# A change to a kernel

A Trainium2 kernel in raw Bass. Each change is traced through the code before it is run; then its result is given, and at the end why.

## The inputs

From the reference program:

~~~python
D_MODEL = 1024
BATCH = 1
SEQ = 256
DEPTH = 2
A_QK_DIM = 64
A_V_DIM = 2 * A_QK_DIM
A_WIDTH = D_MODEL // 2
A_HEADS = A_WIDTH // A_V_DIM
Q_BLOCK = 128
ROPE_THETA = 10000.0
POOL_WINDOWS = (2, 4, 8, 16)
B_WIDTH = D_MODEL // 2
POOL_GROUP = B_WIDTH // len(POOL_WINDOWS)
AB_IN = 3 * A_WIDTH + B_WIDTH
C_DIM = 128
C_HEADS = D_MODEL // C_DIM
C_IN = 4 * D_MODEL
CHUNK = 64
D_FF = ((8 * D_MODEL // 3 + 255) // 256) * 256
ALPHA = (2 * DEPTH) ** 0.25
BETA = (8 * DEPTH) ** -0.25
LN_EPS = 1e-5
N_AB = (DEPTH + 1) // 2
N_C = DEPTH // 2
kernel_name = "diffattn_pool_hgrn2_macaron_deepnorm"
_drawn_inputs = setup_inputs
def setup_inputs(seed: int = 0) -> dict:
    key = jax.random.key(seed)
    ks = jax.random.split(key, 20)
    def n(k, shape, s):
        return jax.random.normal(k, shape, jnp.float32) * s
    x = n(ks[0], (BATCH, SEQ, D_MODEL), 1.0)
    offsets = jax.random.randint(ks[1], (BATCH, 1), 0, 4096, dtype=jnp.int32)
    positions = offsets + jnp.arange(SEQ, dtype=jnp.int32)[None, :]
    return {
        "x": x,
        "positions": positions,
        "ln_gain": 1.0 + n(ks[2], (DEPTH, 3, D_MODEL), 0.05),
        "ln_bias": n(ks[3], (DEPTH, 3, D_MODEL), 0.02),
        "ffn1_w_in": n(ks[4], (DEPTH, D_MODEL, 2 * D_FF), D_MODEL ** -0.5),
        "ffn1_w_out": n(ks[5], (DEPTH, D_FF, D_MODEL), BETA * D_FF ** -0.5),
        "ffn2_w_in": n(ks[6], (DEPTH, D_MODEL, 2 * D_FF), D_MODEL ** -0.5),
        "ffn2_w_out": n(ks[7], (DEPTH, D_FF, D_MODEL), BETA * D_FF ** -0.5),
        "ab_w_in": n(ks[8], (N_AB, D_MODEL, AB_IN), D_MODEL ** -0.5),
        "ab_w_o": n(ks[9], (N_AB, A_WIDTH + B_WIDTH, D_MODEL), BETA * (A_WIDTH + B_WIDTH) ** -0.5),
        "diff_lambda": n(ks[10], (N_AB, 4, A_QK_DIM), 0.1),
        "diff_subln": 1.0 + n(ks[11], (N_AB, A_V_DIM), 0.05),
        "pool_w": n(ks[12], (N_AB, len(POOL_WINDOWS), POOL_GROUP, POOL_GROUP), POOL_GROUP ** -0.5),
        "pool_scale": 1.0 + n(ks[13], (N_AB, B_WIDTH), 0.1),
        "c_w_in": n(ks[14], (N_C, D_MODEL, C_IN), D_MODEL ** -0.5),
        "c_w_o": n(ks[15], (N_C, D_MODEL, D_MODEL), BETA * D_MODEL ** -0.5),
        "c_norm": 1.0 + n(ks[16], (N_C, C_DIM), 0.05),
        "hgrn_gamma": n(ks[17], (DEPTH, D_MODEL), 0.1),
    }
def setup_inputs(seed=0):
    import zlib
    import numpy as np
    out = dict(_drawn_inputs(seed))
    spreads = {}
    factors = {'diff_subln': 5.021, 'pool_scale': 2.676, 'c_norm': 5.266, 'hgrn_gamma': 8.0}
    for name, (base, spread) in spreads.items():
        noise = np.random.default_rng([zlib.crc32(name.encode()), seed]).standard_normal(out[name].shape)
        drawn = base * np.exp(spread * noise) if base else spread * noise
        out[name] = __import__('jax').numpy.asarray(drawn.astype(out[name].dtype))
    for name, factor in factors.items():
        out[name] = (out[name] * factor).astype(out[name].dtype)
    return out
~~~

## The kernel

This version passes the check below. Parts that the changes do not touch are left out, as marked.

~~~python
from contextlib import ExitStack
import concourse.bass as bass
from concourse import mybir
ALU = mybir.AluOpType
ACT = mybir.ActivationFunctionType
AX = mybir.AxisListType
F32 = mybir.dt.float32
F32R = mybir.dt.float32r
I32 = mybir.dt.int32
U8 = mybir.dt.uint8
P = 128
D = 1024
SEQ = 256
# ... lines 14 to 16 left out
FC = 256
NC = D_FF // FC
# ... lines 19 to 24 left out
UNIT = 2048
RAW = 3
RING = 6
PIECES = 4
# ... lines 29 to 41 left out
C_ID = 0
C_CAUSAL = C_ID + P
# ... lines 44 to 49 left out
def build(nc, x, positions, ln_gain, ln_bias, ffn1_w_in, ffn1_w_out, ffn2_w_in, ffn2_w_out, ab_w_in, ab_w_o,
          diff_lambda, diff_subln, pool_w, pool_scale, c_w_in, c_w_o, c_norm, hgrn_gamma, consts, out):
    with ExitStack() as ctx:
        def sb(name, shape, dt=F32):
            return ctx.enter_context(nc.sbuf_tensor(name, shape, dt))
        def sem(name):
            return ctx.enter_context(nc.semaphore(name))
        raw = sb("raw", [P, RAW, UNIT])
        w_hi = sb("w_hi", [P, RING, UNIT], F32R)
        w_lo = sb("w_lo", [P, RING, UNIT], F32R)
        x_tok = sb("x_tok", [P, TT, D])
        xT_both = sb("xT", [P, KB, 2, SEQ], F32R)
        xT_hi, xT_lo = xT_both[:, :, 0], xT_both[:, :, 1]
        hT_hi = sb("hT_hi", [P, 2, 512], F32R)
        hT_lo = sb("hT_lo", [P, 2, 512], F32R)
        ffn_tok = sb("ffn_tok", [P, 2, TT, FC])
# ... lines 66 to 68 left out
        ident = sb("ident", [P, P])
# ... lines 70 to 77 left out
        sm_max = sb("sm_max", [P, TT, 2, 2])
        sm_sum = sb("sm_sum", [P, TT, 2, HEADS_A])
        sm_fac = sb("sm_fac", [P, TT, 4])
        eps_sum = sb("eps_sum", [P, TT, HEADS_A])
        pos_f = sb("pos_f", [P, TT])
        ssq = sb("ssq", [P, 2, 8])
        kq_own = sb("kq_own", [P, 2, TT, 2])
        pos_i = sb("pos_i", [P, TT], I32)
        psum = ctx.enter_context(nc.psum_tensor("psum", [P, 8, 512], F32))
        bank = [psum[:, i] for i in (0, 1, 4, 5, 2, 3, 6, 7)]
        pair = [psum[:, 2 * i:2 * i + 2] for i in (0, 2, 1, 3)]
        Y = [bank[0:2], bank[2:4]]
        G = bank[4:6]
        T = bank[6:8]
        U = [G, T]
        hid_T = ffn_tok[:, 1].rearrange("p j f -> p (j f)")
# ... lines 94 to 103 stand in the diff
        gate_summed, up_summed = sem("gate_summed"), sem("up_summed")
        y_done, var_ready, rstd_ready, x_ready = sem("y_done"), sem("var_ready"), sem("rstd_ready"), sem("x_ready")
        xT_done, xT_hi_ready, xT_lo_ready = sem("xT_done"), sem("xT_hi_ready"), sem("xT_lo_ready")
        dve_step, act_step, pool_step = sem("dve_step"), sem("act_step"), sem("pool_step")
        out_stored = sem("out_stored")
        S = {n: sem(n) for n in (
            "ab_tables_landed", "pool_tables_landed", "angles_ready", "sincos_ready", "lambda_products", "lambda_exps",
            "rope_done", "u_ready", "v_ready", "qkT_done", "qkT_ready",
            "scores_done", "maxima_ready", "probs_ready", "weights_ready", "weightsT_done", "weightsT_ready", "o_done",
            "eps_ready", "o_squares", "o_rms", "o_ready", "oT_done", "oT_hi", "oT_lo",
            "dT_done", "dT_ready", "poolT_done", "poolT_hi", "poolT_lo",
            "c_tables_landed", "gamma_landed", "bound_args", "bound_exps", "bound_ready",
            "qf_sigmoids", "q_ready", "f_ready", "logf_hi", "logf_lo", "val_ready", "gate_ready",
            "kqT_done", "kqT_ready", "exponents_done", "decays_ready", "factors_ready",
            "levels_done", "head_scores_ready", "klT_done", "klT_ready", "state_done", "state_ready",
            "head_done", "head_squares", "head_rms", "head_ready", "head_gated", "headT_done", "headT_hi",
# ... lines 120 to 135 left out
        FFN = {"F0": (0, ffn1_w_in, ffn1_w_out), "F1": (0, ffn2_w_in, ffn2_w_out),
               "F2": (1, ffn1_w_in, ffn1_w_out), "F3": (1, ffn2_w_in, ffn2_w_out)}
# ... lines 138 to 148 left out
        for m, name in enumerate(ORDER):
            if name in FFN:
                kinds = "AB" + "ABO" * (NC - 1) + "Y"
# ... lines 152 to 173 left out
        def x_half(h):
            return slice(h * 512, (h + 1) * 512)
# ... lines 176 to 180 left out
        def columns(parts):
            w = D // parts
            return [slice(i * w, (i + 1) * w) for i in range(parts)]
# ... lines 184 to 234 left out
        forwards, backwards = slice(None), slice(None, None, -1)
        ORDERED = ((forwards, forwards), (forwards, backwards))
        @block.sync
        def _(sp):
            def load_gate_up(n, n_static, w, kh, c):
                load_halves(n, n_static, w, kh, 2, 0, c)
            def load_halves(n, n_static, w, kh, parts, g0, c):
                sp.wait_ge(lo_ready, n - RAW + 1)
                dst = raw[:, n_static % RAW].rearrange("p (k g f) -> p k g f", k=4, g=2)
                src = w.rearrange("(k p) (g f) -> p k g f", p=P, g=parts)
                for g in range(2):
                    sp.dma_start(dst[:, :, g], src[:, 4 * kh:4 * kh + 4, g0 + g, bass.ds(c * FC, FC)]
                                 ).then_inc(raw_landed[n_static % RAW], 16)
            def load_piece(n, k, w):
                p = PIECES * n + k
                sp.dma_start(raw[:, n, k * 512:(k + 1) * 512].rearrange("p (g f) -> p g f", g=2),
                             w.rearrange("(k p) (g f) -> p k g f", p=P, g=2)[:, p % KB, :, bass.ds((p // KB) * FC, FC)]
                             ).then_inc(piece_landed[p], 16)
            def load_x(t, h):
                cs = x_half(h)
# ... lines 255 to 261 stand in the diff
                load_x(1, 1)
                for n in range(1, RAW):
                    for k in range(PIECES):
                        load_piece(n, k, w)
            def load_rows(n, n_static, w, c):
                sp.wait_ge(lo_ready, n - RAW + 1)
                for k in range(2):
                    sp.dma_start(raw[:, n_static % RAW, k * D:(k + 1) * D], w[bass.ds((2 * c + k) * P, P), :]
                                 ).then_inc(raw_landed[n_static % RAW], 16)
            for name in ORDER:
                s0 = phases[name]
                if name in FFN:
                    layer, w_in, w_out = FFN[name]
                    wi, wo = w_in[layer], w_out[layer]
                    if s0 == 0:
                        load_first(wi)
# ... lines 278 to 291 left out
                else:
                    w_in, w_out, order = ((ab_w_in[0], ab_w_o[0], AB_CHUNKS) if name == "AB"
                                          else (c_w_in[0], c_w_o[0], C_CHUNKS))
                    for j, c in enumerate(order):
                        for kh in range(2):
# ... lines 297 to 302 left out
                            for k in range(0, 4, 2):
                                sp.dma_start(
                                    raw[:, n % RAW, k * 512:(k + 2) * 512].rearrange("p (k f) -> p k f", k=2),
# ... lines 306 to 312 left out
            for t, parts in ((0, 2), (1, 4)):
                for q, cs in enumerate(columns(parts)):
# ... lines 315 to 318 left out
                    sp.dma_start(out[0, t * P:(t + 1) * P, cs], x_tok[:, t, cs]).then_inc(out_stored, 16)
            sp.wait_ge(out_stored, 16 * 6)
        @block.scalar
        def _(act):
            steps = [0]
            def step(ins):
                steps[0] += 1
                ins.then_inc(act_step, 1)
                act.wait_ge(act_step, steps[0])
            def split_hi(n, i=None):
                slot, use = n % RAW, n // RAW - 1
                if n >= N_UNITS:
                    return
                if i is None:
                    act.wait_ge(raw_landed[slot], 32 * (use + 1))
                    if n >= RING:
                        used, value, _ = used_by[n - RING]
                        act.wait_ge(used, value)
                else:
                    used, value, per_iteration = used_by[n - RING]
                    act.wait_ge(raw_landed[slot], i * (32 * RING // RAW) + 32 * (use + 1))
                    act.wait_ge(used, i * per_iteration + value)
                nc.scalar.copy(w_hi[:, n % RING], raw[:, slot]).then_inc(hi_ready, 1)
            def split_hi_piece(n, k):
# ... lines 343 to 352 stand in the diff
                    nc.scalar.copy(xT_hi[:, 4 * h:4 * h + 4, t * P:(t + 1) * P],
                                   T[h].rearrange("p (k f) -> p k f", k=4)).then_inc(xT_hi_ready, 1)
            def ffn_silu(name, t, c, g):
                act.wait_ge(chunk_done[t], c + (CHUNKS_BEFORE[name] + 1))
                nc.scalar.activation(ffn_tok[:, 0, t], g[:, 0:FC], ACT.Silu).then_inc(silu_ready, 1)
            def ffn_hidT(name, c, par):
                act.wait_ge(hidT_done, c + (SILUS[name] * N_HIDDEN_T + 1))
                nc.scalar.copy(hT_hi[:, par], T[0]).then_inc(hidT_hi, 1)
            def fold_silu(name, c, j):
                act.wait_ge(gate_summed, c * 2 + (SILUS[name] * 2 * N_FOLD + j - 3))
                nc.scalar.activation(ffn_tok[:, 0, j], ffn_tok[:, 0, j], ACT.Silu).then_inc(silu_ready, 1)
            def fold_hid_hi(name, c, par):
                act.wait_ge(hid_ready, c * 2 + (2 * SILUS[name] * NC + 2))
                nc.scalar.copy(hT_hi[:, par], hid_T).then_inc(hidT_hi, 1)
            def ffn(name, m):
                s0, hid = phases[name], 2 * SILUS[name] * NC
# ... lines 369 to 415 left out
                for t in range(TT):
# ... lines 417 to 420 left out
                    nc.scalar.copy(tile_half(hT_hi[:, 0], t), tile_half(T[0], t)).then_inc(hidT_hi, 1)
                    if t == 0:
                        split_hi(n + 3)
            def mix_ab(m):
# ... lines 425 to 433 left out
                nc.scalar.copy(v_tok[:, 0], G[0]).then_inc(S["v_ready"], 1)
# ... lines 435 to 441 left out
                nc.scalar.copy(v_tok[:, 1], G[1]).then_inc(S["v_ready"], 1)
# ... lines 443 to 456 left out
                for g in range(4):
                    act.wait_ge(S["poolT_done"], g // 2 + 1)
                    nc.scalar.activation(xT_hi[:, 4 + g], bank[4 + g // 2][:, (g % 2) * SEQ:(g % 2 + 1) * SEQ],
# ... lines 460 to 466 left out
                for t in range(TT):
                    act.wait_ge(S["oT_done"], t + 1)
                    nc.scalar.activation(xT_hi[:, 0:4, t * P:(t + 1) * P],
# ... lines 470 to 483 left out
            def dT_copy(b):
                act.wait_ge(S["dT_done"], b + 1)
                nc.scalar.copy(dT[:, 2 * b:2 * b + 2], bank[4 + b].rearrange("p (g f) -> p g f", g=2)
                               ).then_inc(S["dT_ready"], 1)
            def u_copy(t):
                act.wait_ge(chunk_done[t], CHUNKS_BEFORE["AB"] + 4)
                nc.scalar.copy(u_tok[:, t], G[t]).then_inc(S["u_ready"], 1)
            def wT_copy(it):
                t = it % 2
                act.wait_ge(S["weightsT_done"], it + 1)
                nc.scalar.copy(wT[t].rearrange("p h b f -> p (h b f)"), bank[2 * t][:, 0:2 * P * (t + 1)]
                               ).then_inc(S["weightsT_ready"], 1)
            def squares(t):
                act.wait_ge(S["o_done"], t + 1)
                for h in range(HEADS_A):
                    col = 4 * t + h
                    ins = nc.scalar.activation(arena[:, 4096 + col * P:4096 + (col + 1) * P],
                                               T[t][:, h * P:(h + 1) * P], ACT.Square,
# ... lines 502 to 619 left out
            def value(v, t, src):
                chunk_landed(C_CHUNKS.index(("v", v)), t)
                nc.scalar.copy(val[v][:, t], src).then_inc(S["val_ready"], 1)
# ... lines 623 to 630 left out
            def log_decay(g):
                par = g % 2
                act.wait_ge(S["f_ready"], 2 * g + 2)
                step(nc.scalar.activation(logf, logf, ACT.Ln))
                if g >= 2:
                    act.wait_ge(S["exponents_done"], 4 * (g - 1))
                nc.scalar.copy(hT_hi[:, par].rearrange("p (t f) -> p t f", t=TT), logf).then_inc(S["logf_hi"], 1)
            def head_kqT(hd):
# ... lines 639 to 641 left out
                nc.scalar.copy(kqT[:, hd % 2].rearrange("p a f -> p (a f)"), bank[0]).then_inc(S["kqT_ready"], 1)
# ... lines 643 to 649 left out
            def head_klT(hd):
                act.wait_ge(S["klT_done"], hd + 1)
                nc.scalar.copy(klT, bank[0][:, 0:P]).then_inc(S["klT_ready"], 1)
            def head_state(hd):
                act.wait_ge(S["state_done"], hd + 1)
                nc.scalar.copy(state, bank[0][:, 0:P]).then_inc(S["state_ready"], 1)
            def head_squares(hd):
                act.wait_ge(S["head_done"], hd + 1)
                for t in range(TT):
                    col = 2 * (hd % 2) + t
                    nc.scalar.activation(bank[1][:, (2 + t) * P:(3 + t) * P], bank[1][:, t * P:(t + 1) * P],
                                         ACT.Square, accum_out=ssq[:, 0, col:col + 1]).then_inc(S["head_squares"], 1)
            def head_norm(hd):
                act.wait_ge(S["head_rms"], hd + 1)
                for t in range(TT):
                    col = 2 * (hd % 2) + t
                    nc.scalar.activation(o_half[hd // 4][:, t, (hd % 4) * P:(hd % 4 + 1) * P],
                                         bank[1][:, t * P:(t + 1) * P], ACT.Copy, scale=ssq[:, 1, col:col + 1]
                                         ).then_inc(S["head_ready"], 1)
            def oT_split(p):
# ... lines 670 to 679 stand in the diff
            split_hi_piece(1, 0)
            first_xT_split(0, 1)
            first_xT_split(1, 1)
            for k in range(1, PIECES):
                split_hi_piece(1, k)
            for k in range(PIECES):
                split_hi_piece(2, k)
            for m, name in enumerate(ORDER):
                if name == "AB":
                    mix_ab(m)
                elif name == "C":
                    mix_c(m)
                else:
                    ffn(name, m)
            for q, cs in enumerate(columns(4)):
                if q % 2:
                    act.wait_ge(x_ready, 4 * len(ORDER) - 2 + q + 1)
                    act.dma_start(out[0, P:2 * P, cs], x_tok[:, 1, cs]).then_inc(out_stored, 16)
        @block.vector
        def _(dve):
            steps = [0]
            def step(ins):
                steps[0] += 1
                ins.then_inc(dve_step, 1)
                dve.wait_ge(dve_step, steps[0])
            def split_lo(n, i=None):
                if n >= N_UNITS:
                    return
                dve.wait_ge(hi_ready, n + 1 if i is None else i * RING + (n + 1))
                nc.vector.tensor_tensor(w_lo[:, n % RING], raw[:, n % RAW], w_hi[:, n % RING].bitcast(F32),
                                        ALU.subtract).then_inc(lo_ready, 1)
            def split_lo_piece(n, k):
                if k == PIECES - 1:
                    dve.wait_ge(hi_ready, n + 1)
                else:
                    dve.wait_ge(piece_hi, (PIECES - 1) * n + k + 1)
# ... lines 716 to 725 stand in the diff
                    dve.wait_ge(xT_hi_ready, 4 * m + 2 * t + h + 1)
                    dst = (slice(None), slice(4 * h, 4 * h + 4), slice(t * P, (t + 1) * P))
                    nc.vector.tensor_tensor(xT_lo[dst], T[h].rearrange("p (k f) -> p k f", k=4),
                                            xT_hi[dst].bitcast(F32), ALU.subtract).then_inc(xT_lo_ready, 1)
            def norm_stats(name, t):
                n, factor = NORMS[name]
                y = Y if name in FFN else Y_MIX[name]
                for h in range(2):
                    dve.wait_ge(y_done, 4 * n + 2 * t + h + 1)
                    xs = x_tok[:, t, h * 512:(h + 1) * 512]
                    step(nc.vector.scalar_tensor_tensor(out=xs, in0=y[t][h], scalar=factor, in1=xs,
                                                        op0=ALU.mult, op1=ALU.add))
                    step(nc.vector.bn_stats(stats[:, t, h], xs))
                step(nc.vector.bn_aggr(mv[:, t], stats[:, t].rearrange("p a b -> p (a b)")))
                nc.vector.tensor_scalar(veps[:, t:t + 1], mv[:, t, 1:2], 1.0, LN_EPS / ALPHA ** 2, ALU.mult, ALU.add
# ... lines 741 to 745 left out
            def norm_gain(name, t):
                n = NORMS[name][0]
                dve.wait_ge(var_ready, 2 * n + t + 1)
                dve.wait_ge(gb_landed, 32 * (n + 1))
                for h in range(2):
                    xs = x_tok[:, t, h * 512:(h + 1) * 512]
                    ins = nc.vector.scalar_tensor_tensor(out=xs, in0=xs, scalar=mv[:, t, 0:1],
                                                         in1=ln_gb[:, 0, h * 512:(h + 1) * 512],
                                                         op0=ALU.subtract, op1=ALU.mult)
                step(ins)
            def norm_scale(name, t, parts=columns(2)):
                n = NORMS[name][0]
                dve.wait_ge(rstd_ready, 2 * n + t + 1)
                for cs in parts:
                    nc.vector.scalar_tensor_tensor(out=x_tok[:, t, cs], in0=x_tok[:, t, cs], scalar=rstd[:, t:t + 1],
# ... lines 761 to 765 left out
            def ffn_hidden(name, t, g, nth, hid):
                dve.wait_ge(silu_ready, nth + (2 * SILUS[name] * NC + 1))
                nc.vector.tensor_tensor(hid, g[:, FC:2 * FC], ffn_tok[:, 0, t], ALU.mult).then_inc(hid_ready, 1)
            def ffn_hidT(name, c, par):
                dve.wait_ge(hidT_hi, c + (SILUS[name] * NH + 1))
                nc.vector.tensor_tensor(hT_lo[:, par], T[0], hT_hi[:, par].bitcast(F32),
                                        ALU.subtract).then_inc(hidT_lo, 1)
# ... lines 773 to 783 left out
            def fold_hid_lo(name, c, par):
                dve.wait_ge(hidT_hi, c + (SILUS[name] * NH + 1))
                nc.vector.tensor_tensor(hT_lo[:, par], hid_T, hT_hi[:, par].bitcast(F32),
                                        ALU.subtract).then_inc(hidT_lo, 1)
# ... lines 788 to 852 left out
            def last_hidT(name, t):
                dve.wait_ge(hidT_hi, NC + t + SILUS[name] * NH)
                nc.vector.tensor_tensor(tile_half(hT_lo[:, 0], t), tile_half(T[0], t),
                                        tile_half(hT_hi[:, 0], t).bitcast(F32), ALU.subtract).then_inc(hidT_lo, 1)
            def rope_tables():
                dve.wait_ge(S["ab_tables_landed"], 16 * 5)
                step(nc.vector.tensor_copy(pos_f[:], pos_i[:]))
                a3 = ang[:, 0].rearrange("p (t f) -> p t f", t=TT)
                for t in range(TT):
                    step(nc.vector.tensor_scalar(a3[:, t], invf, pos_f[:, t:t + 1], None, ALU.mult))
                step(nc.vector.tensor_scalar(ang[:, 1], ang[:, 0], 0.15915494309189535, ROUND, ALU.mult, ALU.add))
                step(nc.vector.tensor_scalar(ang[:, 2], ang[:, 1], ROUND, None, ALU.subtract))
                src = ang[:, 0]
                for part in (TWO_PI_1, TWO_PI_2, TWO_PI_3):
                    step(nc.vector.scalar_tensor_tensor(out=ang[:, 3], in0=ang[:, 2], scalar=-part, in1=src,
                                                        op0=ALU.mult, op1=ALU.add))
                    src = ang[:, 3]
                step(nc.vector.tensor_scalar(ang[:, 4], ang[:, 3], 3.1415925, -3.1415925, ALU.min, ALU.max))
                step(nc.vector.tensor_scalar(ang[:, 1], ang[:, 4], -1.0, None, ALU.mult))
                step(nc.vector.tensor_tensor(ang[:, 1], ang[:, 1], ang[:, 4], ALU.max))
                nc.vector.tensor_scalar(ang[:, 5], ang[:, 1], -1.0, 1.5707963267948966, ALU.mult, ALU.add
                                        ).then_inc(S["angles_ready"], 1)
                for a in range(2):
# ... lines 876 to 878 left out
                    if a == 0:
                        step(ins)
                    else:
                        ins.then_inc(S["lambda_products"], 1)
            def head_constants():
                dve.wait_ge(S["lambda_exps"], 1)
                step(nc.vector.tensor_tensor(lam[:, 4:5], lam[:, 3:4], lam[:, 2:3], ALU.subtract))
                step(nc.vector.tensor_scalar(lam[:, 5:6], lam[:, 4:5], LAMBDA_INIT, None, ALU.subtract))
                factor = (1.0 - LAMBDA_INIT) * P ** 0.5
                step(nc.vector.tensor_scalar(cols[:, 0:1], cols[:, 0:1], factor, None, ALU.mult))
            def rope(i, t):
# ... lines 890 to 901 left out
                step(ins)
                nc.vector.tensor_tensor(o[:, :, 0], o[:, :, 0], tmp[:, :, 0], ALU.subtract)
                nc.vector.tensor_tensor(o[:, :, 1], o[:, :, 1], tmp[:, :, 1], ALU.add).then_inc(S["rope_done"], 1)
            def mix_ab(m):
# ... lines 906 to 929 left out
                for g in range(4):
                    dve.wait_ge(S["poolT_hi"], 2 * (g // 2) + 2)
                    nc.vector.scalar_tensor_tensor(
                        out=xT_lo[:, 4 + g], in0=bank[4 + g // 2][:, (g % 2) * SEQ:(g % 2 + 1) * SEQ],
                        scalar=cols[:, 2 + g:3 + g], in1=xT_hi[:, 4 + g].bitcast(F32),
                        op0=ALU.mult, op1=ALU.subtract).then_inc(S["poolT_lo"], 1)
# ... lines 936 to 938 left out
                for t in range(TT):
                    dve.wait_ge(S["o_rms"], t + 1)
                    nc.vector.tensor_tensor(o_tok[:, t].rearrange("p (h f) -> p h f", h=4),
                                            T[t].rearrange("p (h f) -> p h f", h=4),
                                            ssq[:, 1, 4 * t:4 * t + 4].unsqueeze(2).to_broadcast([P, 4, P]),
                                            ALU.mult).then_inc(S["o_ready"], 1)
                for t in range(TT):
                    dve.wait_ge(S["oT_hi"], t + 1)
                    nc.vector.scalar_tensor_tensor(
                        out=xT_lo[:, 0:4, t * P:(t + 1) * P], in0=bank[2 + t].rearrange("p (h f) -> p h f", h=4),
                        scalar=cols[:, 0:1], in1=xT_hi[:, 0:4, t * P:(t + 1) * P].bitcast(F32),
                        op0=ALU.mult, op1=ALU.subtract).then_inc(S["oT_lo"], 1)
                    split_lo(s0 + AHEAD + 10 + t)
                norm("AB", 0)
            def maxima(it):
# ... lines 954 to 959 left out
                step(ins)
                nc.vector.tensor_reduce(sm_max[:, t], score[t], AX.X, ALU.max, negate=True
                                        ).then_inc(S["maxima_ready"], 1)
            def weights(it):
                hp, t = it // 2, it % 2
                hs = slice(2 * hp, 2 * hp + 2)
                dve.wait_ge(S["probs_ready"], it + 1)
                step(nc.vector.reciprocal(sm_fac[:, t, 0:2], sm_sum[:, t, 1, hs]))
                step(nc.vector.scalar_tensor_tensor(out=sm_fac[:, t, 2:4], in0=sm_fac[:, t, 0:2], scalar=lam[:, 5:6],
# ... lines 969 to 980 left out
            def layer_c_tables():
                dve.wait_ge(S["c_tables_landed"], 16)
                nc.vector.tensor_copy(decay[:].rearrange("p t n f -> p (t n) f"), stage[:, 0:TT * N_DECAY])
                step(nc.vector.tensor_copy(level_mask, stage[:, TT * N_DECAY:]))
            def lower_bound_max():
                dve.wait_ge(S["gamma_landed"], 32)
                step(nc.vector.tensor_tensor(lb_tmp, gam[:, 0], gam[:, 1], ALU.max))
            def lower_bound_arg(l):
                nc.vector.tensor_tensor(gam[:, l], gam[:, l], lb_tmp, ALU.subtract).then_inc(S["bound_args"], 1)
            def lower_bound(part):
                cs = slice(part * 256, (part + 1) * 256)
                g0, g1, total = gam[:, 0, cs], gam[:, 1, cs], lb_tmp[:, cs]
                dve.wait_ge(S["bound_exps"], 1)
                step(nc.vector.tensor_tensor(total, g0, g1, ALU.add))
                step(nc.vector.reciprocal(total, total))
                nc.vector.tensor_tensor(g0, total, g0, ALU.mult)
                step(nc.vector.tensor_tensor(g1, total, g1, ALU.mult))
# ... lines 998 to 1088 left out
            def decays(g, t):
                gs = slice(g * 256, (g + 1) * 256)
                rest, lb, f = ln_gb[:, 0, gs], ln_gb[:, 1, gs], logf[:, t]
                step(nc.vector.tensor_tensor(f, f, rest, ALU.mult))
                step(nc.vector.tensor_tensor(k_tok[:, t], rest, f, ALU.subtract))
# ... lines 1094 to 1096 left out
                for h in range(2):
                    hs = slice(h * P, (h + 1) * P)
# ... lines 1099 to 1101 left out
                step(ins)
            def logf_split(g):
                hi, lo = (a[:, g % 2].rearrange("p (t f) -> p t f", t=TT) for a in (hT_hi, hT_lo))
                dve.wait_ge(S["logf_hi"], g + 1)
                nc.vector.tensor_tensor(lo, logf, hi.bitcast(F32), ALU.subtract).then_inc(S["logf_lo"], 1)
            def head_factors(hd):
# ... lines 1108 to 1131 left out
                for n, a0 in ((QUERY_SIDE, 2), (KEY_SIDE, 0)):
                    ins = nc.vector.tensor_tensor(
                        fac[:, n], exponent(n, slice(None)).rearrange("p b t f -> p t b f"), a[:, a0:a0 + 2], ALU.mult)
                ins.then_inc(S["factors_ready"], 1)
            def head_own(hd):
                if hd:
                    dve.wait_ge(S["head_done"], hd)
                for t in range(TT):
                    own = kq_own[:, (hd // 2) % 2, t, hd % 2:hd % 2 + 1]
                    ins = nc.vector.tensor_scalar(scT[:, t], ident[:], own, None, ALU.mult)
# ... lines 1142 to 1155 left out
                            LV[n].rearrange(one, t=TT, j=LEVELS[n]))
                        steps[0] += 1
                        written = steps[0]
                        ins.then_inc(dve_step, 1)
                    else:
                        nc.vector.copy_predicated(scT[:, n - len(LEVELS)], level_mask[:, n], LV[n]
                                                  ).then_inc(S["head_scores_ready"], 1)
            def head_gate(i, t, h0, h1):
                dve.wait_ge(S["gate_ready"], 2 * i + t + 1)
                dve.wait_ge(S["head_ready"], 2 * (4 * i + h1 - 1) + t + 1)
                o, hs = o_half[i], slice(h0 * P, h1 * P)
                nc.vector.tensor_tensor(o[:, t, hs], o[:, t, hs], gate[i][:, t, hs], ALU.mult
                                        ).then_inc(S["head_gated"], 1)
            def oT_split(p):
                dve.wait_ge(S["headT_hi"], p + 1)
                dst, src = xT_lo[:, 2 * p:2 * p + 2], xT_hi[:, 2 * p:2 * p + 2]
# ... lines 1172 to 1179 stand in the diff
            split_lo_piece(1, 0)
            first_xT_split(0, 1)
            first_xT_split(1, 1)
            for k in range(1, PIECES):
                split_lo_piece(1, k)
            for k in range(PIECES):
                split_lo_piece(2, k)
            for m, name in enumerate(ORDER):
                if name == "AB":
                    mix_ab(m)
                elif name == "C":
                    mix_c(m)
                else:
                    ffn(name, m)
            final_norm(ORDER[-1], 1)
        @block.gpsimd
        def _(pool):
            steps = [0]
            def step(ins):
# ... lines 1199 to 1204 stand in the diff
                for a, src in enumerate((ln_gain, ln_bias)):
                    pool.dma_start(ln_gb[:, a], src[l, j:j + 1].to_broadcast([P, D])).then_inc(gb_landed, 16)
            def norm(n):
                for t in range(TT):
                    pool.wait_ge(var_ready, 2 * n + t + 1)
                    nc.gpsimd.tensor_tensor(rstd[:, t:t + 1], veps[:, t:t + 1], mhalf[:, 0:1], ALU.pow
                                            ).then_inc(rstd_ready, 1)
            pool.wait_ge(lo_ready, RAW + 2)
            with nc.allow_non_contiguous_dma(reason="a few columns of parameters"):
                pool.dma_start(causal[:], consts[:, C_CAUSAL:C_CAUSAL + P]).then_inc(S["ab_tables_landed"], 16)
                pool.dma_start(pos_i[:], positions[0].rearrange("(t p) -> p t", p=P)
                               ).then_inc(S["ab_tables_landed"], 16)
                pool.dma_start(invf, consts[:, C_INVF:C_INVF + 32]).then_inc(S["ab_tables_landed"], 16)
                pool.dma_start(lamv.rearrange("p a b -> p (a b)"),
                               diff_lambda.rearrange("n a b -> n (a b)").to_broadcast([P, 256])
                               ).then_inc(S["ab_tables_landed"], 16)
# ... lines 1221 to 1226 left out
                pool.dma_start(band, consts[:, C_BAND:C_DECAY].rearrange("p (g f) -> p g f", g=4)
                               ).then_inc(S["pool_tables_landed"], 16)
            load_gb(0)
            for n, name in enumerate(ORDER):
                if name == "AB":
                    for t in range(TT):
                        pool.wait_ge(S["eps_ready"], t + 1)
                        pool.wait_ge(S["o_squares"], t + 1)
                        step(nc.gpsimd.tensor_tensor(ssq[:, 0, 4 * t:4 * t + 4], ssq[:, 0, 4 * t:4 * t + 4],
# ... lines 1236 to 1239 left out
                if name == "C":
                    for hd in range(8):
                        pool.wait_ge(S["head_squares"], 2 * hd + 2)
                        cs = slice(2 * (hd % 2), 2 * (hd % 2) + 2)
                        step(nc.gpsimd.tensor_scalar(ssq[:, 0, cs], ssq[:, 0, cs], 1.0 / P, LN_EPS,
# ... lines 1245 to 1250 left out
                if name == "AB":
# ... lines 1252 to 1254 left out
                    pool.dma_start(stage.rearrange("p a b -> p (a b)"), consts[:, C_DECAY:C_END]
# ... lines 1256 to 1259 left out
        def _(pe):
            def xT(m, t):
                for h in range(2):
# ... lines 1263 to 1265 left out
                    for k in range(4):
                        ins = nc.tensor.transpose(T[h][:, k * P:(k + 1) * P][:, ORDERED[ORDER[m] == "C"][t]],
                                                  x_tok[:, t, (4 * h + k) * P:(4 * h + k + 1) * P], ident[:])
                    ins.then_inc(xT_done, 1)
            def three_passes(dst, a_hi, a_lo, b_hi, b_lo, first, last):
                nc.tensor.matmul(dst, a_hi, b_hi, start=first, stop=False)
                nc.tensor.matmul(dst, a_hi, b_lo, start=False, stop=False)
                return nc.tensor.matmul(dst, a_lo, b_hi, start=False, stop=last)
            FIRST, SECOND = range(4), range(4, KB)
            def project(n, i, t, g, blocks=range(KB), landed=False):
                for kh in range(2):
# ... lines 1277 to 1282 left out
                    for kk in kks:
                        k, ts = kk % 4, slice(t * P, (t + 1) * P)
                        ins = three_passes(g, xT_hi[:, kk, ts], xT_lo[:, kk, ts],
                                           w_hi[:, slot, k * 512:(k + 1) * 512], w_lo[:, slot, k * 512:(k + 1) * 512],
# ... lines 1287 to 1291 left out
            def hi_pass(dst, slot, cs, kk):
                return nc.tensor.matmul(dst, w_hi[:, slot, cs], xT_both[:, kk].rearrange("p a f -> p (a f)"),
                                        start=kk == 0, stop=kk == KB - 1)
            def lo_pass(dst, slot, cs, kk):
                return nc.tensor.matmul(dst[:, 0:SEQ], w_lo[:, slot, cs], xT_hi[:, kk], start=False, stop=False)
            def project_fold(n, i, j):
                for kh in range(2):
                    pe.wait_ge(lo_ready, i * RING + (n + kh + 1))
                    slot = (n + kh) % RING
                    for k in range(4):
                        kk = 4 * kh + k
                        for g in range(2):
                            cs = slice(k * 512 + g * FC + j * P, k * 512 + g * FC + (j + 1) * P)
                            dst, passes = U[j][g], (hi_pass, lo_pass) if kk == 0 else (lo_pass, hi_pass)
                            for one in passes:
                                ins = one(dst, slot, cs, kk)
                    if kh == 1:
                        ins.then_inc(chunk_done[j], 1)
                    elif j == 1:
                        ins.then_inc(unit_used, 1)
            def warm(times):
                pe.wait_ge(warm_ready, 1)
                for _ in range(times):
                    nc.tensor.matmul(Y[1][1][:, 0:P], arena[:, 0:P], arena[:, 0:P], start=True, stop=True)
            def first_xT(t, h):
                pe.wait_ge(x_landed[t][h], 16)
                if h:
                    pe.wait_ge(xT_lo_ready, t + 1)
# ... lines 1320 to 1326 stand in the diff
                else:
                    pe.wait_ge(piece_lo, (PIECES - 1) * n + k + 1)
                pe.wait_ge(xT_lo_ready, 2 * (n % 2) + t + 1)
# ... lines 1330 to 1341 stand in the diff
                        for t in range(TT):
                            first_xT(t, 1)
                for t in range(TT):
                    for k in range(PIECES):
                        first_piece(1, k, t)
            def first_chunks(m, n):
                for h, blocks in enumerate((FIRST, SECOND)):
                    pe.wait_ge(xT_lo_ready, 4 * m + 1 + h)
                    project(n, None, 0, G[0], blocks)
                project(n + 2, None, 0, G[1], FIRST)
                xT(m, 1)
                project(n + 2, None, 0, G[1], SECOND)
                pe.wait_ge(xT_lo_ready, 4 * m + 4)
            def rows(n, i, t, a_hi, a_lo, first, last, free, y=Y, ks=(0, 1), hs=(0, 1)):
                pe.wait_ge(lo_ready, n + 1 if i is None else i * RING + (n + 1))
                slot = n % RING
                order = [(k, h) for h in hs for k in range(2)] if last else [(k, h) for k in ks for h in hs]
                for k, h in order:
                    cs = slice(k * D + h * 512, k * D + (h + 1) * 512)
                    ins = three_passes(y[t][h], a_hi(k), a_lo(k), w_hi[:, slot, cs], w_lo[:, slot, cs],
# ... lines 1362 to 1374 left out
            def hidden_T(name, readings, tiles=(0, 1)):
                for t, (nth, src) in zip(tiles, readings):
                    pe.wait_ge(hid_ready, nth + (2 * SILUS[name] * NC + 1))
                    for j in range(2):
                        ins = nc.tensor.transpose(T[0][:, j * SEQ + t * P:j * SEQ + (t + 1) * P],
                                                  src[:, j * P:(j + 1) * P], ident[:])
                ins.then_inc(hidT_done, 1)
            def ffn(name, m):
                s0, hid = phases[name], 2 * SILUS[name] * NC
                if m == 0:
                    program_start()
                    for t in range(TT):
                        pe.wait_ge(hid_ready, hid + 1 + t)
                        for k in range(PIECES):
                            first_piece(2, k, t)
# ... lines 1390 to 1430 left out
            def mix_ab(m):
                s0 = phases["AB"]
                u0 = s0 + 2 * len(AB_CHUNKS)
                def scores(it):
# ... lines 1435 to 1437 left out
                    for h in range(2):
                        for c in range(2):
                            rs = slice(64 * c, 64 * c + 64)
# ... lines 1441 to 1443 left out
                def weights_T(it):
                    t = it % 2
                    pe.wait_ge(S["weights_ready"], it + 1)
                    for h in range(2):
                        for kb in range(t + 1):
                            b = h * (t + 1) + kb
                            ins = nc.tensor.transpose(bank[2 * t][:, b * P:(b + 1) * P],
                                                      wts[t][:, h, kb * P:(kb + 1) * P], ident[:])
                    ins.then_inc(S["weightsT_done"], 1)
                def outputs(it):
                    hp, t = it // 2, it % 2
                    pe.wait_ge(S["weightsT_ready"], it + 1)
                    for h in range(2):
                        hs = slice((2 * hp + h) * P, (2 * hp + h + 1) * P)
                        for kb in range(t + 1):
                            ins = nc.tensor.matmul(T[t][:, hs], wT[t][:, h, kb], v_tok[:, kb, hs],
# ... lines 1460 to 1462 left out
                def out_rows(t, i, ks=(0, 1), hs=(0, 1)):
                    j = OUT_UNITS["AB"][i]
                    ts = slice(t * P, (t + 1) * P)
                    rows(u0 + i, None, t, lambda k: xT_hi[:, 2 * j + k, ts], lambda k: xT_lo[:, 2 * j + k, ts],
# ... lines 1467 to 1474 left out
                for i in range(4):
                    for h in range(HEADS_A):
                        ins = nc.tensor.transpose(bank[i][:, h * P:(h + 1) * P],
                                                  qk_rot[:, i // 2, i % 2, h * P:(h + 1) * P], ident[:])
# ... lines 1479 to 1495 left out
                for g in range(4):
                    dst, us = bank[4 + g // 2][:, (g % 2) * SEQ:(g % 2 + 1) * SEQ], slice(g * P, (g + 1) * P)
                    nc.tensor.matmul(dst, u_tok[:, 0, us], band[:, g, 0:SEQ], start=True, stop=False)
                    ins = nc.tensor.matmul(dst[:, P:SEQ], u_tok[:, 1, us], band[:, g, SEQ:], start=False, stop=True)
# ... lines 1500 to 1518 left out
                for t in range(TT):
                    pe.wait_ge(S["o_ready"], t + 1)
                    for h in range(HEADS_A):
                        ins = nc.tensor.transpose(bank[2 + t][:, h * P:(h + 1) * P],
                                                  o_tok[:, t, h * P:(h + 1) * P], ident[:])
# ... lines 1524 to 1634 left out
            def out_rows(u0, t, j, ks=(0, 1), hs=(0, 1)):
# ... lines 1636 to 1638 left out
                ts = slice(t * P, (t + 1) * P)
                rows(u0 + j, None, t, lambda k: xT_hi[:, 2 * j + k, ts], lambda k: xT_lo[:, 2 * j + k, ts],
                     j == 0, j == 3, t == TT - 1, Y_MIX["C"], ks, hs)
            def head_kqT(hd):
                g, hs = hd // 2, slice((hd % 2) * P, (hd % 2 + 1) * P)
# ... lines 1644 to 1649 left out
                for a, src in enumerate((k_tok, q_tok)):
                    for t in range(TT):
                        ins = nc.tensor.transpose(bank[0][:, (2 * a + t) * P:(2 * a + t + 1) * P], src[:, t, hs],
                                                  ident[:])
                ins.then_inc(S["kqT_done"], 1)
            def head_exponents(hd):
                g, hs = hd // 2, slice((hd % 2) * P, (hd % 2 + 1) * P)
# ... lines 1657 to 1664 left out
                for b, (l0, l1) in enumerate(FACTORS):
                    for t in range(TT):
                        for a in (hi, lo):
                            for half in range(2):
                                rs = slice(64 * half, 64 * half + 64)
# ... lines 1670 to 1672 left out
            def head_levels(hd):
                hs = slice((hd % 4) * P, (hd % 4 + 1) * P)
                pe.wait_ge(S["factors_ready"], 2 * hd + 1)
                for n in range(NL):
# ... lines 1677 to 1685 left out
                    if n == 3:
                        pe.wait_ge(S["kqT_ready"], KQT_BEFORE_STATE[hd])
                        nc.tensor.transpose(bank[0][:, 0:P], fac[:, 0, 0], ident[:]).then_inc(S["klT_done"], 1)
# ... lines 1689 to 1692 left out
            def head_outputs(hd):
                hs = slice((hd % 4) * P, (hd % 4 + 1) * P)
# ... lines 1695 to 1704 left out
            def head_oT(p):
# ... lines 1706 to 1712 left out
                for h in range(2):
                    hh = 2 * p + h
                    for t in range(TT):
                        ins = nc.tensor.transpose(OT_BANK[p][:, (2 * h + t) * P:(2 * h + t + 1) * P][:, ORDERED[True][t]],
                                                  o_half[hh // 4][:, t, (hh % 4) * P:(hh % 4 + 1) * P], ident[:])
# ... lines 1718 to 1725 left out
def shape_constants():
# ... lines 1727 to 1729 left out
    c[:, C_ID:C_ID + P] = p == f
# ... lines 1731 to 1763 left out
_INS = ["x", "positions", "ln_gain", "ln_bias", "ffn1_w_in", "ffn1_w_out", "ffn2_w_in", "ffn2_w_out", "ab_w_in",
# ... lines 1765 to 1781 left out
~~~

## The check

Each version is built for the chip and then run in the instruction-level simulator with its race detector on. The run must end, and the outputs must be finite and agree with the reference within bounds. A version can fail by a data race, a semaphore race, a deadlock, NaN or inf, wrong values, a read of memory that it has not written, or a refusal by the build. The simulator fills memory that was never written with NaN and refuses most reads of bytes that still belong to an earlier tile.

## Change 1, to the kernel above

~~~diff
--- before.py
+++ after.py
@@ -94,10 +94,11 @@
         raw_landed = [sem(f"raw_landed{i}") for i in range(RAW)]
         piece_landed = [sem(f"piece_landed{i}") for i in range(RAW * PIECES)]
         piece_hi, piece_lo = sem("piece_hi"), sem("piece_lo")
-        warm_ready = sem("warm_ready")
+        warm_ready, ident_ready = sem("warm_ready"), sem("ident_ready")
+        first_T_done, first_T_hi, first_T_lo = sem("first_T_done"), sem("first_T_hi"), sem("first_T_lo")
         hi_ready, lo_ready, unit_used = sem("hi_ready"), sem("lo_ready"), sem("unit_used")
         x_landed = [[sem(f"x_landed{t}_{h}") for h in range(2)] for t in range(TT)]
-        const_landed, gb_landed = sem("const_landed"), sem("gb_landed")
+        gb_landed = sem("gb_landed")
         chunk_done = [sem(f"chunk_done{t}") for t in range(TT)]
         silu_ready, hid_ready, hidT_done, hidT_hi, hidT_lo = (
             sem("silu_ready"), sem("hid_ready"), sem("hidT_done"), sem("hidT_hi_ready"), sem("hidT_lo_ready"))
@@ -255,7 +256,7 @@
                 sp.dma_start(x_tok[:, t, cs], x[0, t * P:(t + 1) * P, cs]).then_inc(x_landed[t][h], 16)
             def load_first(w):
                 load_x(0, 0)
-                load_piece(0, 0, w)
+                load_x(1, 0)
                 for k in range(1, PIECES):
                     load_piece(0, k, w)
                 load_x(0, 1)
@@ -343,10 +344,13 @@
                 act.wait_ge(piece_landed[PIECES * n + k], 16)
                 cs = slice(k * 512, (k + 1) * 512)
                 nc.scalar.copy(w_hi[:, n, cs], raw[:, n, cs]).then_inc(hi_ready if k == PIECES - 1 else piece_hi, 1)
-            def first_xT_split(t, h):
+            def first_block_split():
+                act.wait_ge(first_T_done, 1)
+                nc.scalar.copy(xT_hi[:, 0, 0:P], T[0][:, 0:P]).then_inc(first_T_hi, 1)
+            def first_xT_split(t, h, k0=0):
                 act.wait_ge(xT_done, 2 * h + t + 1)
-                nc.scalar.copy(xT_hi[:, 4 * h:4 * h + 4, t * P:(t + 1) * P],
-                               T[t].rearrange("p (k f) -> p k f", k=4)).then_inc(xT_hi_ready, 1)
+                nc.scalar.copy(xT_hi[:, 4 * h + k0:4 * h + 4, t * P:(t + 1) * P],
+                               T[t].rearrange("p (k f) -> p k f", k=4)[:, k0:]).then_inc(xT_hi_ready, 1)
             def xT_split(m, t):
                 for h in range(2):
                     act.wait_ge(xT_done, 4 * m + 2 * t + h + 1)
@@ -670,10 +674,11 @@
                 act.wait_ge(S["headT_done"], p + 1)
                 nc.scalar.activation(xT_hi[:, 2 * p:2 * p + 2], OT_BANK[p].rearrange("p (h f) -> p h f", h=2),
                                      ACT.Copy, scale=cols[:, 1:2]).then_inc(S["headT_hi"], 1)
-            act.dma_start(ident[:], consts[:, C_ID:C_ID + P]).then_inc(const_landed, 16)
-            act.dma_start(x_tok[:, 1, x_half(0)], x[0, P:2 * P, x_half(0)]).then_inc(x_landed[1][0], 16)
-            first_xT_split(0, 0)
+            w_first = ffn1_w_in[0].rearrange("(k p) (g f) -> p k g f", p=P, g=2)[:, 0, :, 0:FC]
+            act.dma_start(raw[:, 0, 0:512].rearrange("p (g f) -> p g f", g=2), w_first).then_inc(piece_landed[0], 16)
+            first_block_split()
             split_hi_piece(0, 0)
+            first_xT_split(0, 0, 1)
             first_xT_split(1, 0)
             for k in range(1, PIECES):
                 split_hi_piece(0, k)
@@ -716,10 +721,14 @@
                 cs = slice(k * 512, (k + 1) * 512)
                 nc.vector.tensor_tensor(w_lo[:, n, cs], raw[:, n, cs], w_hi[:, n, cs].bitcast(F32), ALU.subtract
                                         ).then_inc(lo_ready if k == PIECES - 1 else piece_lo, 1)
-            def first_xT_split(t, h):
+            def first_block_split():
+                dve.wait_ge(first_T_hi, 1)
+                nc.vector.tensor_tensor(xT_lo[:, 0, 0:P], T[0][:, 0:P], xT_hi[:, 0, 0:P].bitcast(F32), ALU.subtract
+                                        ).then_inc(first_T_lo, 1)
+            def first_xT_split(t, h, k0=0):
                 dve.wait_ge(xT_hi_ready, 2 * h + t + 1)
-                dst = (slice(None), slice(4 * h, 4 * h + 4), slice(t * P, (t + 1) * P))
-                nc.vector.tensor_tensor(xT_lo[dst], T[t].rearrange("p (k f) -> p k f", k=4),
+                dst = (slice(None), slice(4 * h + k0, 4 * h + 4), slice(t * P, (t + 1) * P))
+                nc.vector.tensor_tensor(xT_lo[dst], T[t].rearrange("p (k f) -> p k f", k=4)[:, k0:],
                                         xT_hi[dst].bitcast(F32), ALU.subtract).then_inc(xT_lo_ready, 1)
             def xT_split(m, t):
                 for h in range(2):
@@ -1172,8 +1181,9 @@
                 nc.vector.scalar_tensor_tensor(out=dst, in0=OT_BANK[p].rearrange("p (h f) -> p h f", h=2), scalar=cols[:, 1:2], in1=src.bitcast(F32),
                                                op0=ALU.mult, op1=ALU.subtract).then_inc(S["headT_lo"], 1)
             nc.vector.memset(arena[:, 0:P], 0.0).then_inc(warm_ready, 1)
-            first_xT_split(0, 0)
+            first_block_split()
             split_lo_piece(0, 0)
+            first_xT_split(0, 0, 1)
             first_xT_split(1, 0)
             for k in range(1, PIECES):
                 split_lo_piece(0, k)
@@ -1199,6 +1209,8 @@
                 steps[0] += 1
                 ins.then_inc(pool_step, 1)
                 pool.wait_ge(pool_step, steps[0])
+            step(nc.gpsimd.memset(ident[:], 1.0))
+            nc.gpsimd.affine_select(ident[:], ident[:], [[-1, P]], ALU.is_equal, 0.0, 0, 1).then_inc(ident_ready, 1)
             step(nc.gpsimd.memset(mhalf[:], -0.5))
             def load_gb(n):
                 l, j = divmod(n, 3)
@@ -1320,7 +1332,17 @@
                 for k in range(4):
                     ins = nc.tensor.transpose(T[t][:, k * P:(k + 1) * P],
                                               x_tok[:, t, (4 * h + k) * P:(4 * h + k + 1) * P], ident[:])
+                    if t == 0 and h == 0 and k == 0:
+                        ins.then_inc(first_T_done, 1)
                 ins.then_inc(xT_done, 1)
+            def first_block():
+                ts = slice(0, P)
+                pe.wait_ge(piece_hi, 1)
+                pe.wait_ge(first_T_lo, 1)
+                nc.tensor.matmul(G[0], xT_hi[:, 0, ts], w_hi[:, 0, 0:512], start=True, stop=False)
+                nc.tensor.matmul(G[0], xT_lo[:, 0, ts], w_hi[:, 0, 0:512], start=False, stop=False)
+                pe.wait_ge(piece_lo, 1)
+                nc.tensor.matmul(G[0], xT_hi[:, 0, ts], w_lo[:, 0, 0:512], start=False, stop=False)
             def first_piece(n, k, t):
                 if k == PIECES - 1:
                     pe.wait_ge(lo_ready, n + 1)
@@ -1330,12 +1352,13 @@
                 project(n - n % 2, None, t, G[t], (4 * (n % 2) + k,), landed=True)
             def program_start():
                 warm(6)
-                pe.wait_ge(const_landed, 16)
+                pe.wait_ge(ident_ready, 1)
                 first_xT(0, 0)
-                warm(4)
+                warm(2)
                 first_xT(1, 0)
-                warm(2)
-                for k in range(PIECES):
+                first_block()
+                first_piece(0, 0, 1)
+                for k in range(1, PIECES):
                     for t in range(TT):
                         first_piece(0, k, t)
                     if k == 1:
~~~

### Trace

1. Hunks in order.
 - Semaphores: `ident_ready`, `first_T_done`, `first_T_hi` and `first_T_lo` are added and `const_landed` goes.
 - Sync: `load_piece(0, 0, w)` becomes `load_x(1, 0)`.
 - Scalar helpers: `first_block_split` copies `T[0][:, 0:P]` into `xT_hi[:, 0, 0:P]`, and `first_xT_split` gains `k0`.
 - Scalar start: the ident and x DMAs go. A DMA of weight piece 0 into `raw[:, 0, 0:512]` comes in.
 - Vector helpers and start: the matching `xT_lo` split, with `first_T_lo`.
 - GpSimd: `ident` is built by memset and `affine_select`.
 - PE: `first_xT` increments `first_T_done` after the k=0 transpose. `first_block` makes three matmuls into `G[0]`. `program_start` is reordered.

2. Identity: who writes it before the first read? `step(nc.gpsimd.memset(ident[:], 1.0))` waits on `pool_step` 1. Then `affine_select` runs with pattern `[[-1, P]]`, `is_equal`, fill 0.0, base 0 and channel multiplier 1. The tested value is p - f, so 1.0 stays on the diagonal. Partition 0 keeps f=0, partition 64 keeps f=64 and partition 127 keeps f=127. The wait between the two also covers the eight cores. Its completion raises `ident_ready` to 1, and PE waits for 1 before `first_xT(0, 0)`. The `mhalf` memset is the next `step`, takes `pool_step` to 2 and touches other bytes. `head_own` on VectorE reads `ident` much later, behind PE results that follow `ident_ready`. The operand is in SBUF, legal for GpSimd.

3. DMAs: is each landing counted once? `x_landed[1][0]` gets 16 from the sync queue instead of the scalar queue, and PE waits for 16. `piece_landed[0]` gets 16 from the scalar DMA alone, because sync's loop is `range(1, PIECES)`. The source `[:, 0, :, 0:FC]` equals `load_piece` at p=0: block 0, columns 0:256 of both halves. `split_hi_piece(0, 0)` waits for 16. Nothing collides.

4. Deadlock: scalar issues its DMA and waits for `first_T_done` 1. PE produces that after `warm_ready`, `ident_ready` and `x_landed[0][0]`, none of which needs scalar. Vector then needs `first_T_hi` 1. Scalar splits piece 0 (`piece_hi` 1), and vector splits its low part (`piece_lo` 1). PE needs `x_landed[1][0]`, then `piece_hi` 1, `first_T_lo` 1 and `piece_lo` 1. All are reachable without a later PE instruction, so no cycle forms.

5. Coverage of xT. Block 0, tile 0 comes from the new split. `first_xT_split(0, 0, 1)` writes blocks 1:4 with source `[:, 1:]`, which is three blocks on each side. Tile 1 has k0=0 and writes blocks 0:4. The h=1 calls write blocks 4:8. `xT_hi_ready` and `xT_lo_ready` still rise once per `first_xT_split`, so `2 * h + t + 1` keeps its meaning.

6. Accumulation in `G[0]`. `first_block` opens with `start=True` on block 0, then adds lo·hi and hi·lo. `first_piece(0, 0, 1)` opens `G[1]`, a different bank. Then k=1,2,3 run for both tiles. For k=1, t=0, `first_piece` waits for `xT_lo_ready` 1, which covers blocks 1 to 3. The `start` expression inside `project` is among the lines left out; the replaced call made block 0 the first, and block 1 still follows block 0. The three products are the same terms as in `three_passes`. The values are right provided the reads in step 7 are.

7. `T[0]` during the first transposes. `bank` lists psum indices (0,1,4,5,2,3,6,7), so `T[0]` is psum bank 6, bytes 0..2047 of that bank. PE loops k=0..3:
 - k=0 writes columns 0:128 and increments `first_T_done`.
 - k=1 writes 128:256, k=2 writes 256:384 and k=3 writes 384:512, and only k=3 raises `xT_done`.
 Between k=0 and k=1 PE has no wait. Scalar waits only `act.wait_ge(first_T_done, 1)` and then reads `T[0][:, 0:P]`.
 Question: is the scalar read kept apart from transposes 1 to 3? The bytes are disjoint: 0:512 against 512:2048. The bank is the same, and all four quadrants are used by both. The Trainium skill's PSUM page says any two engines touching one bank and quadrant at once collide, disjoint columns included, and that guarding goes by bank × quadrant and not by address. Nothing orders the scalar copy after k=3 or holds k=1 until `first_T_hi`. The three transposes are next in the PE queue and can be executing when the copy starts. The suspicion stays open as an unordered bank access.

8. Second pair in the same bank. Vector waits `first_T_hi` 1 and reads `T[0][:, 0:P]`. Transposes 1 to 3 are not ordered against that read either. Scalar's `first_xT_split(0, 0, 1)` waits only for `xT_done` 1 and reads columns 128:512 of bank 6. It follows `split_hi_piece(0, 0)`, which waits for a DMA, but it has no wait on `first_T_lo`. So the scalar and vector reads are unordered too; the same page counts reads against reads.

9. Does the earlier code keep this exclusion? Before, in the start-up, scalar read `T[t]` only after `xT_done`, given by the k=3 transpose, and vector only after `xT_hi_ready`. In `mix_ab`, vector waits `poolT_hi` for `2 * (g // 2) + 2`, which is both halves of a bank, before reading the first half. That is bank-grain ordering, and the new split departs from it.

10. Reuse of `T[0]` by `first_xT(0, 1)`: PE waits `xT_lo_ready` 1. Vector gave that after its own earlier block-0 read and after scalar's `xT_hi_ready`, so both early reads are finished. The warm matmuls write `Y[1][1]`, psum bank 5, and touch no new access. `first_block` reads `xT_hi[:, 0]` behind `first_T_lo`, which implies `first_T_hi`. These close.

11. Weighing. Identity, DMA counts, block coverage and accumulation hold. The fault met first is bank 6: PE transposes k=1..3 against the scalar read released by k=0, unordered on every schedule. The vector and scalar reads follow as a second pair. The remaining doubt is whether the detector judges PSUM by bank or only by bytes, since by bytes all is disjoint. The check names a bank conflict as a race, so the forecast is a reported race in the start-up.

Verdict before the run: it fails with a data race (chance of passing: 30 in 100).

### Result

The version failed with a data race.

~~~text
PsumBankConflict: PSUM bank conflict (core 0): Activation READ(psum) and the earlier PE WRITE(psum) both use PSUM bank 6, partitions 0-31, and nothing orders them: the earlier instruction is PE instruction #10 and engine Activation is only synchronized with PE instructions through #7.
Prior Instruction I-3390 :  PE Matmult out=[dt.float32@psum_set+3456:[[4096, 128], [1, 128]]] in=[dt.float32@ident_set:[[128, 128], [1, 128]], dt.float32@x_tok_set+384:[[2048, 128], [1, 128]]] start_tensor_calc=True stop_tensor_calc=True is_transpose=True tile_size=(128, 128) tile_position=(0, 0)  update:S[xT_done]++1
Current Instruction I-743 : ACT TensorCopy wait:S[first_T_done]>=1 out=[dt.float32r@xT_set:[[4096, 128], [1, 128]]] in=[dt.float32@psum_set+3072:[[4096, 128], [1, 128]]]  update:S[first_T_hi]++1
~~~

## Trying a fix

Step 7 found it: PE instruction #10 is a later transpose into bank 6, the Activation copy is synchronized only through #7, the k=0 transpose behind `first_T_done`. The early block needs its own bank; `Y[0][0]` is idle then, which also removes step 8's pairs.

~~~diff
--- before.py
+++ after.py
@@ -347,5 +347,5 @@
             def first_block_split():
                 act.wait_ge(first_T_done, 1)
-                nc.scalar.copy(xT_hi[:, 0, 0:P], T[0][:, 0:P]).then_inc(first_T_hi, 1)
+                nc.scalar.copy(xT_hi[:, 0, 0:P], Y[0][0][:, 0:P]).then_inc(first_T_hi, 1)
             def first_xT_split(t, h, k0=0):
                 act.wait_ge(xT_done, 2 * h + t + 1)
@@ -724,5 +724,5 @@
             def first_block_split():
                 dve.wait_ge(first_T_hi, 1)
-                nc.vector.tensor_tensor(xT_lo[:, 0, 0:P], T[0][:, 0:P], xT_hi[:, 0, 0:P].bitcast(F32), ALU.subtract
+                nc.vector.tensor_tensor(xT_lo[:, 0, 0:P], Y[0][0][:, 0:P], xT_hi[:, 0, 0:P].bitcast(F32), ALU.subtract
                                         ).then_inc(first_T_lo, 1)
             def first_xT_split(t, h, k0=0):
@@ -1331,5 +1331,6 @@
                     pe.wait_ge(xT_lo_ready, t + 1)
                 for k in range(4):
-                    ins = nc.tensor.transpose(T[t][:, k * P:(k + 1) * P],
+                    dst = Y[0][0] if (t, h, k) == (0, 0, 0) else T[t]
+                    ins = nc.tensor.transpose(dst[:, k * P:(k + 1) * P],
                                               x_tok[:, t, (4 * h + k) * P:(4 * h + k + 1) * P], ident[:])
                     if t == 0 and h == 0 and k == 0:
~~~

Psum bank 0 receives only the k=0 transpose, then the scalar and vector reads in semaphore order. PE waits for `first_T_lo` before any output rows reuse it, while bank 6 is read only after `xT_done`. Warm matmuls stay in bank 5, and no count changes. The remaining risk is a second fault, perhaps in the left-out `start` or increment lines of `project`; a pass is likely. Chance of passing: 88 in 100.

The patched version passed the check.

The run confirms the patched version in the simulator; it was not run on a chip. The patch cures the fault: the early reads share no bank with transposes 1 to 3, at the price of borrowing bank 0, and the early start stays. The forecast's "only" for banks 0 and 6 holds for the start-up: later `ffn_hidT` reads `T[0]` after `hidT_done`, and output rows write bank 0. No other printed place needs mending. The try's "needs its own bank" is too strong: holding the k=1 transpose until `first_T_lo` would order the same accesses within bank 6, at the price of a PE wait; that variant was not run.

## Why change 1 failed

The rule, on the Trainium skill's PSUM page, goes by bank and quadrant, so disjoint columns do not separate two engines. In the start-up the old kernel kept it because ScalarE read `T[t]` only after `xT_done`, raised by k=3. On a chip (not run), the same page says an overlap raises an error and mostly corrupts the colliding read, so the failing version could be harmed whenever the accesses overlap.

The trace in hindsight. Step 7 decided it, and the result names its pair, with k=3 as the write.

One sentence in step 11 is false: the check as printed lists a data race and a semaphore race, and does not name a bank conflict. The result, not that text, shows that a bank conflict counts as a data race.

The doubt in step 11, whether the detector judges PSUM by bank or by bytes, is settled: disjoint bytes in one bank and quadrant are reported when two engines touch them and nothing orders them. The second pair in step 8, ScalarE and VectorE reading bank 6 unordered, is real in the failing code but no run reports it. The patched version lacks it, since VectorE's early read is in bank 0. Step 6 rested on the `start` expression in left-out lines; the passing run, which keeps `first_block`, supports it in the simulator.

To carry over. When a semaphore is moved to an earlier instruction of a group so that a reader can start sooner, check whether the rest of the group still writes the same PSUM bank and quadrants; disjoint columns do not separate two engines.
